# Finer start-up weight loads with their own semaphores, a reordered first channel-major pass, and later issue of the small input loads

A Trainium2 kernel in raw Bass, reviewed for correctness before it was run.

## The reference

~~~python
import math
import jax, jax.numpy as jnp
from jax import lax
import numpy as np
D_MODEL = 1024
BATCH = 1
SEQ = 256
DEPTH = 2
N_MIXERS = 2
N_POOL_LAYERS = (DEPTH + 1) // 2
N_ATTN_LAYERS = DEPTH // 2
POOL_WINDOWS = (2, 4, 8, 16)
N_POOL_GROUPS = len(POOL_WINDOWS)
POOL_GROUP_DIM = D_MODEL // N_POOL_GROUPS
HEAD_DIM = 64
N_Q_HEADS = D_MODEL // HEAD_DIM
N_KV_HEADS = 4
GQA_GROUP = N_Q_HEADS // N_KV_HEADS
WINDOW = 128
BLOCK = 128
ROPE_THETA = 500000.0
ROT_DIM = HEAD_DIM // 4
D_FF = 2816
LN_EPS = 1e-5
DEEPNORM_ALPHA = (2 * DEPTH) ** 0.25
DEEPNORM_BETA = (8 * DEPTH) ** -0.25
NEG_INF = -1e30
kernel_name = "hybrid_pool_swa_sink_macaron_deepnorm"
def layer_norm(x, g, b):
    xf = x.astype(jnp.float32)
    mu = jnp.mean(xf, axis=-1, keepdims=True)
    xc = xf - mu
    var = jnp.mean(xc * xc, axis=-1, keepdims=True)
    y = xc * lax.rsqrt(var + LN_EPS) * g.astype(jnp.float32) + b.astype(jnp.float32)
    return y.astype(x.dtype)
def post_norm(x, sub, g, b):
    return layer_norm(DEEPNORM_ALPHA * x + sub, g, b)
def swiglu(x, w_gate, w_up, w_down):
    h = jax.nn.silu(x @ w_gate) * (x @ w_up)
    return h @ w_down
def pool_mixer(x, w, b, scale):
    B, S, D = x.shape
    xf = x.astype(jnp.float32)
    cs = jnp.pad(jnp.cumsum(xf, axis=1), ((0, 0), (1, 0), (0, 0)))
    csg = cs.reshape(B, S + 1, N_POOL_GROUPS, POOL_GROUP_DIM)
    t = jnp.arange(S)
    means = []
    for g, win in enumerate(POOL_WINDOWS):
        lo = jnp.maximum(t + 1 - win, 0)
        cnt = jnp.minimum(t + 1, win).astype(jnp.float32)
        seg = csg[:, 1:, g] - csg[:, lo, g]
        means.append(seg / cnt[None, :, None])
    pooled = jnp.stack(means, axis=2)
    u = (pooled - xf.reshape(B, S, N_POOL_GROUPS, POOL_GROUP_DIM)).astype(x.dtype)
    y = jnp.einsum('bsgc,gcd->bsgd', u, w).reshape(B, S, D) + b
    return y * scale
def rotary_tables(positions):
    inv_freq = ROPE_THETA ** (-jnp.arange(0, ROT_DIM, 2, dtype=jnp.float32) / ROT_DIM)
    ang = positions.astype(jnp.float32)[..., None] * inv_freq
    return jnp.cos(ang)[:, :, None, :], jnp.sin(ang)[:, :, None, :]
def apply_partial_rotary(t, cos, sin):
    tf = t.astype(jnp.float32)
    half = ROT_DIM // 2
    t1 = tf[..., :half]
    t2 = tf[..., half:ROT_DIM]
    rot = jnp.concatenate([t1 * cos - t2 * sin, t2 * cos + t1 * sin], axis=-1)
    return jnp.concatenate([rot, tf[..., ROT_DIM:]], axis=-1).astype(t.dtype)
def swa_sink_attention(x, cos, sin, w_qkv, b_qkv, sinks, w_o, b_o):
    B, S, D = x.shape
    nb = S // BLOCK
    qkv = x @ w_qkv + b_qkv
    q, k, v = jnp.split(qkv, [N_Q_HEADS * HEAD_DIM, (N_Q_HEADS + N_KV_HEADS) * HEAD_DIM], axis=-1)
    q = apply_partial_rotary(q.reshape(B, S, N_Q_HEADS, HEAD_DIM), cos, sin)
    k = apply_partial_rotary(k.reshape(B, S, N_KV_HEADS, HEAD_DIM), cos, sin)
    v = v.reshape(B, S, N_KV_HEADS, HEAD_DIM)
    q = q.reshape(B, nb, BLOCK, N_KV_HEADS, GQA_GROUP, HEAD_DIM)
    def band(t):
        t = t.reshape(B, nb, BLOCK, N_KV_HEADS, HEAD_DIM)
        prev = jnp.pad(t[:, :-1], ((0, 0), (1, 0), (0, 0), (0, 0), (0, 0)))
        return jnp.concatenate([prev, t], axis=2)
    kb, vb = band(k), band(v)
    s = jnp.einsum('bnqkgd,bnskd->bkgnqs', q, kb).astype(jnp.float32) * (HEAD_DIM ** -0.5)
    qi = jnp.arange(BLOCK)[:, None] + BLOCK
    kj = jnp.arange(2 * BLOCK)[None, :]
    diff = qi - kj
    in_win = (diff >= 0) & (diff < WINDOW)
    key_pos = jnp.arange(nb)[:, None, None] * BLOCK - BLOCK + kj[None]
    valid = in_win[None] & (key_pos >= 0)
    s = jnp.where(valid, s, NEG_INF)
    sink = sinks.astype(jnp.float32).reshape(N_KV_HEADS, GQA_GROUP)[None, :, :, None, None, None]
    m = jnp.maximum(jnp.max(s, axis=-1, keepdims=True), sink)
    p = jnp.exp(s - m)
    denom = jnp.sum(p, axis=-1, keepdims=True) + jnp.exp(sink - m)
    p = (p / denom).astype(x.dtype)
    o = jnp.einsum('bkgnqs,bnskd->bnqkgd', p, vb).reshape(B, S, N_Q_HEADS * HEAD_DIM)
    return o @ w_o + b_o
def setup_inputs(seed: int = 0) -> dict:
    key = jax.random.key(seed)
    ks = jax.random.split(key, 16)
    f32 = jnp.float32
    D, F = D_MODEL, D_FF
    QKV = (N_Q_HEADS + 2 * N_KV_HEADS) * HEAD_DIM
    x = jax.random.normal(ks[0], (BATCH, SEQ, D), f32)
    offs = jax.random.randint(ks[1], (BATCH, 1), 0, 1024, dtype=jnp.int32)
    positions = jnp.arange(SEQ, dtype=jnp.int32)[None, :] + offs
    ln_g = 1.0 + 0.02 * jax.random.normal(ks[2], (DEPTH, 3, D), f32)
    ln_b = 0.02 * jax.random.normal(ks[3], (DEPTH, 3, D), f32)
    ffn_w_gate = jax.random.normal(ks[4], (DEPTH, 2, D, F), f32) * D ** -0.5
    ffn_w_up = jax.random.normal(ks[5], (DEPTH, 2, D, F), f32) * D ** -0.5
    ffn_w_down = jax.random.normal(ks[6], (DEPTH, 2, F, D), f32) * (F ** -0.5 * DEEPNORM_BETA)
    pool_w = jax.random.normal(ks[7], (N_POOL_LAYERS, N_POOL_GROUPS, POOL_GROUP_DIM, POOL_GROUP_DIM), f32) * (POOL_GROUP_DIM ** -0.5 * DEEPNORM_BETA)
    pool_b = 0.01 * jax.random.normal(ks[8], (N_POOL_LAYERS, D), f32)
    pool_scale = 1.0 + 0.1 * jax.random.normal(ks[9], (N_POOL_LAYERS, D), f32)
    attn_w_qkv = jax.random.normal(ks[10], (N_ATTN_LAYERS, D, QKV), f32) * D ** -0.5
    attn_b_qkv = 0.01 * jax.random.normal(ks[11], (N_ATTN_LAYERS, QKV), f32)
    attn_sinks = 0.5 * jax.random.normal(ks[12], (N_ATTN_LAYERS, N_Q_HEADS), f32)
    attn_w_o = jax.random.normal(ks[13], (N_ATTN_LAYERS, N_Q_HEADS * HEAD_DIM, D), f32) * ((N_Q_HEADS * HEAD_DIM) ** -0.5 * DEEPNORM_BETA)
    attn_b_o = 0.01 * jax.random.normal(ks[14], (N_ATTN_LAYERS, D), f32)
    return {"x": x, "positions": positions, "ln_g": ln_g, "ln_b": ln_b,
            "ffn_w_gate": ffn_w_gate, "ffn_w_up": ffn_w_up, "ffn_w_down": ffn_w_down,
            "pool_w": pool_w, "pool_b": pool_b, "pool_scale": pool_scale,
            "attn_w_qkv": attn_w_qkv, "attn_b_qkv": attn_b_qkv, "attn_sinks": attn_sinks,
            "attn_w_o": attn_w_o, "attn_b_o": attn_b_o}
def reference(x, positions, ln_g, ln_b, ffn_w_gate, ffn_w_up, ffn_w_down,
              pool_w, pool_b, pool_scale,
              attn_w_qkv, attn_b_qkv, attn_sinks, attn_w_o, attn_b_o):
    cos, sin = rotary_tables(positions)
    for i in range(DEPTH):
        x = post_norm(x, 0.5 * swiglu(x, ffn_w_gate[i, 0], ffn_w_up[i, 0], ffn_w_down[i, 0]), ln_g[i, 0], ln_b[i, 0])
        j = i // N_MIXERS
        if i % N_MIXERS == 0:
            mix = pool_mixer(x, pool_w[j], pool_b[j], pool_scale[j])
        else:
            mix = swa_sink_attention(x, cos, sin, attn_w_qkv[j], attn_b_qkv[j], attn_sinks[j], attn_w_o[j], attn_b_o[j])
        x = post_norm(x, mix, ln_g[i, 1], ln_b[i, 1])
        x = post_norm(x, 0.5 * swiglu(x, ffn_w_gate[i, 1], ffn_w_up[i, 1], ffn_w_down[i, 1]), ln_g[i, 2], ln_b[i, 2])
    return x
_drawn_inputs = setup_inputs
def setup_inputs(seed=0):
    import zlib
    import numpy as np
    out = dict(_drawn_inputs(seed))
    spreads = {}
    factors = {'pool_b': 8.0, 'attn_b_qkv': 8.0, 'attn_sinks': 8.0, 'attn_b_o': 8.0}
    for name, (base, spread) in spreads.items():
        noise = np.random.default_rng([zlib.crc32(name.encode()), seed]).standard_normal(out[name].shape)
        drawn = base * np.exp(spread * noise) if base else spread * noise
        out[name] = __import__('jax').numpy.asarray(drawn.astype(out[name].dtype))
    for name, factor in factors.items():
        out[name] = (out[name] * factor).astype(out[name].dtype)
    return out
~~~

## The kernel before

This version passed the check below.

Parts that the change does not touch are left out, as marked.

~~~python
import math
from contextlib import ExitStack
import numpy as np
import concourse.bass as bass
from concourse import mybir
P = 128
D = 1024
S = 256
F = 2816
KT = D // P
TT = S // P
UNITS = F // P
FFNS = 4
HD = 64
NQ = 16
NKV = 4
ROT = 16
HALF = ROT // 2
THETA = 500000.0
WINDOWS = (2, 4, 8, 16)
GC = D // len(WINDOWS)
ALPHA = 4.0 ** 0.25
EPS = 1e-5
SCALE = HD ** -0.5
NEG = -1e30
LAST = 3
QKV_UNITS = 6
POOL_UNITS = 2
WO_UNITS = 8
RAW_UNITS = 1
FIRST = 2
DIRECT = (0, 1, UNITS - 1)
WIDE = UNITS - len(DIRECT)
G0 = [0, UNITS, 2 * UNITS, 3 * UNITS + QKV_UNITS]
D0 = [0, UNITS + POOL_UNITS, 2 * UNITS + POOL_UNITS, 3 * UNITS + POOL_UNITS + WO_UNITS]
G_QKV = 3 * UNITS
D_POOL = UNITS
D_WO = 3 * UNITS + POOL_UNITS
X0 = [g - RAW_UNITS for g in G0]
X_QKV = G_QKV - RAW_UNITS
EXTRA = 2
G_SLOTS = 3
D_SLOTS = 4
T_EVENT = {1: 1, 2: 2, 3: 3, 4: 4}
SQUARED = {1: 1, 2: 1, 3: 1, 4: 1, 5: 0}
FFN_NORM = [0, 2, 3, 5]
FFN_EVENT = [0, 1, 2, 4]
QKV_EVENT = 3
def trunk_kernel(nc, x, positions, ln_g, ln_b, w_gate, w_up, w_down, pool_w, pool_b, pool_scale,
# ... lines 50 to 53 left out
    ALU = mybir.AluOpType
    ACT = mybir.ActivationFunctionType
    AX = mybir.AxisListType
    with ExitStack() as ctx:
        def sb(name, shape, dt=f32):
            return ctx.enter_context(nc.sbuf_tensor(name, shape, dt))
        def sem(name):
            return ctx.enter_context(nc.semaphore(name))
# ... lines 62 to 66 left out
        d_lo = sb("d_lo", [P, D_SLOTS, 1024], f32r)
        xT = sb("xT", [P, KT, 2, S], f32r)
        xT_hi, xT_lo = xT[:, :, 0, :], xT[:, :, 1, :]
        hT_hi = sb("hT_hi", [P, D_SLOTS, S], f32r)
        hT_lo = sb("hT_lo", [P, D_SLOTS, S], f32r)
        xn = sb("xn", [P, TT, D])
        q_sb = sb("q_sb", [P, TT, 512])
        kx = sb("kx", [P, 1024 + 256 + P])
        gu = sb("gu", [P, 2, 2, S])
# ... lines 76 to 78 left out
        aux = sb("aux", [P, 1536])
        cst = sb("cst", [P, 4, P])
        stats = sb("stats", [P, 2, 6])
        sums = sb("sums", [P, 2])
        mv = sb("mv", [P, 2, 2])
        rstd = sb("rstd", [P, 2, 2])
        mhalf = sb("mhalf", [P, 1])
        pos_i = sb("pos_i", [P, TT], i32)
        ang = sb("ang", [P, 8, TT, HALF])
        invf = sb("invf", [P, HALF])
        rot = sb("rot", [P, TT, 3, HALF])
        sinkb = sb("sinkb", [P, NQ])
        sm = sb("sm", [P, 2, 6, 4])
        vd = sb("vd", [P, TT, NKV, HD])
        qT = sb("qT", [P, KT, S])
        kT = sb("kT", [P, NKV, S])
        band = qT[:, :, :].rearrange("p k s -> p (k s)")[:, 0:4 * 384].rearrange("p (g c) -> p g c", g=4)
        xf = qT[:, :, :].rearrange("p k s -> p (k s)").rearrange("p (t k s) -> p t k s", t=TT, k=KT)
        uT = [v.rearrange("p (k s) -> p k s", k=KT) for v in (q_sb[:, :, :].rearrange("p t c -> p (t c)"), kT[:, :, :].rearrange("p g s -> p (g s)"))]
        centred = q_sb[:, :, :].rearrange("p t c -> p (t c)")
        squares_out = gu[:, :, :, :].rearrange("p u a s -> p (u a s)")
        pool_s = q_sb[:, :, :].rearrange("p t c -> p (t c)")
        pool_bs = kT[:, :, :].rearrange("p g s -> p (g s)")
        kd = kx[:, 0:1024].rearrange("p (t g e d) -> p t g e d", t=TT, g=NKV, e=2)
        sc = [gu[:, :, :, :].rearrange("p u a s -> p (u a s)")[:, 0:4 * (P + 1)].rearrange("p (h j) -> p h j", h=4),
              hf_sink[:, :].rearrange("p (h j) -> p h j", h=4)]
        pT0 = kx[:, 0:512].rearrange("p (h q) -> p h q", h=4)
        pT1 = gb[:, 1, :].rearrange("p (b h q) -> p b h q", b=2, h=4)
        ps = ctx.enter_context(nc.psum_tensor("ps", [P, 8, 512], f32))
        ACC = [[ps[:, 2 * t + h, :] for h in range(2)] for t in range(TT)]
        WORK = 4
        g_in = [sem("g_in0"), sem("g_in1")]
        unit0_in = [sem("gate_low_k_in"), sem("gate_high_k_in"), sem("unit0_down_in")]
        d_in = [sem("d_in0"), sem("d_in1")]
        g_hi_done = sem("g_hi_done")
        g_lo_done = sem("g_lo_done")
        d_hi_done = sem("d_hi_done")
        d_lo_done = sem("d_lo_done")
        d_scaled = sem("pool_weights_scaled")
        bias_done = sem("pool_bias_done")
        g_used = sem("g_used")
        d_used = sem("d_used")
        low_done = sem("gate_up_low_read")
        gu_done = sem("gate_up_read")
        silu_done = sem("silu_done")
# ... lines 124 to 133 left out
        tr_done = sem("tr_done")
        xf_lo_done = sem("xf_lo_done")
        xf_up_done = sem("xf_up_done")
        x_hi_done = sem("x_hi_done")
        x_lo_done = sem("x_lo_done")
# ... lines 139 to 141 left out
        x_in = [sem("x_in0"), sem("x_in1")]
        small_in = sem("small_in")
        band_in = sem("band_in")
        scale_in = sem("ln_scale_in")
# ... lines 146 to 150 left out
        ident_in = sem("ident_in")
        cst_in = sem("cst_in")
        consts = sem("consts")
        zeros_done = sem("zeros_done")
# ... lines 155 to 166 left out
        m_done = sem("m_done")
        e_done = sem("e_done")
        p_done = sem("p_done")
        pT_ps = sem("pT_ps")
        pT_a = sem("pT_a")
        pT_v = sem("pT_v")
        oT_ps = sem("oT_ps")
        oT_hi_done = sem("oT_hi_done")
        oT_lo_done = sem("oT_lo_done")
        y_done = sem("y_done")
        out_done = sem("out_done")
        WO_AT = ((), (), (2, 3), (), (4, 5), (6,), (7,), ())
        TASKS = [(g, n) for g in range(NKV) for n in range(TT)]
        def ln_scale(n):
            return aux[:, 0:D] if n == 1 else gb[:, 0, :]
        def ln_offset(n):
            return kx[:, 0:D] if n == 1 else aux[:, 0:D] if n == 4 else gb[:, 1, :]
        def square_count(n):
            return sum(m <= n for m in SQUARED)
        def d_count(E):
            return E - (POOL_UNITS if E > D_POOL else 0)
        def pool_raw(j):
            return raw_d[:, (D_POOL // 2) % 2, j, :]
        def after(eng, s, value):
            if not isinstance(value, int) or value > 0:
                eng.wait_ge(s, value)
        def raw_unit(G, half):
            c = raw_g[:, (G // 2) % 2, half, :].rearrange("p (k f) -> p k f", k=KT)
            return c[:, :, (G % 2) * P:(G % 2 + 1) * P]
        def raw_qkv(G, half):
            return raw_g[:, (G // 2) % 2, G % 2, half * 1024:(half + 1) * 1024].rearrange("p (k f) -> p k f", k=KT)
        def g_slot(f, u):
            if f is None:
# ... lines 200 to 215 left out
        def g_half(buf, slot, half):
            return buf[:, slot, half * 1024:(half + 1) * 1024].rearrange("p (k f) -> p k f", k=KT)
        def split_unit(f, u):
            return (X_QKV + u, G_QKV + u, raw_qkv) if f is None else (X0[f] + u, G0[f] + u, raw_unit)
        def unit_bank(u, m):
            return ps[:, WORK + 2 * (u % 2) + m, :]
        def x_bank(e, t, q):
# ... lines 223 to 228 left out
        def _(sp):
            gate_v = w_gate.rearrange("l i (k p) f -> (l i) p k f", p=P)
            up_v = w_up.rearrange("l i (k p) f -> (l i) p k f", p=P)
            down_v = w_down.rearrange("l i (u p) d -> (l i) p u d", p=P)
            qkv_v = w_qkv[0].rearrange("(k p) c -> p k c", p=P)
            wo_v = w_o[0].rearrange("(u p) d -> p u d", p=P)
            pool_v = pool_w[0].rearrange("g (k p) d -> p k g d", p=P)
            def load_gate_up(f, c, it=0):
                C = G0[f] // 2 + c
                if f == 0 and c == 2:
                    sp.wait_ge(g_used, RAW_UNITS)
                if f > 0 or c >= 2:
                    sp.wait_ge(g_lo_done, 2 * (X0[f] + 2 * c - 2) + 8 * it)
                dst = raw_g[:, C % 2, :, :].rearrange("p m (k f) -> p m k f", k=KT)
                for m, w in enumerate((gate_v, up_v)):
                    sp.dma_start(dst[:, m], w[f, :, :, bass.ds(2 * P * c + 4 * P * it, 2 * P)]).then_inc(g_in[C % 2], 16)
            def load_down(f, c, it=0):
                E = D0[f] // 2 + c
                after(sp, d_lo_done, d_count(2 * (E - 1)) + 4 * it)
                if E == D_POOL // 2 + 2:
                    sp.wait_ge(acc_done, 8)
                for m in range(2):
                    sp.dma_start(raw_d[:, E % 2, m, :], down_v[f, :, bass.ds(2 * c + m + 4 * it, 1), :].rearrange("p a d -> p (a d)")).then_inc(d_in[E % 2], 16)
            def load_d(E, srcs):
                after(sp, d_lo_done, d_count(2 * (E - 1)))
                for m, src in enumerate(srcs):
                    dst = raw_d[:, E % 2, m, :]
                    sp.dma_start(dst.rearrange("p (g d) -> p g d", g=4) if len(src.shape) == 3 else dst, src).then_inc(d_in[E % 2], 16)
            def load_first(m, half, s):
                dst = raw_g[:, 0, m, :].rearrange("p (k f) -> p k f", k=KT)
                ks = slice(4 * half, 4 * half + 4)
                sp.dma_start(dst[:, ks, :], (gate_v, up_v)[m][0, :, ks, 0:2 * P]).then_inc(s, 16)
            for t in range(TT):
                sp.dma_start(xn[:, t, :], x[0, t * P:(t + 1) * P, :]).then_inc(x_in[t], 16)
                load_first(0, t, unit0_in[t])
            for half in range(2):
                load_first(1, half, g_in[0])
            sp.dma_start(raw_d[:, 0, 0, :], down_v[0, :, 0, :]).then_inc(unit0_in[2], 16)
            load_gate_up(0, 1)
            for h in range(2):
                sp.dma_start(raw_d[:, 0, 1, 512 * h:512 * (h + 1)], down_v[0, :, 1, 512 * h:512 * (h + 1)]).then_inc(d_in[0], 16)
            load_down(0, 1)
            for f in range(FFNS):
                if f > 0:
                    for c in range(1 if f == 3 else 0, 2):
                        load_gate_up(f, c)
                    for c in range(2):
                        load_down(f, c)
                load_gate_up(f, 2)
                load_down(f, 2)
                with sp.Fori(0, (UNITS // 2 - 3) // 2) as it:
                    for c in range(3, 5):
                        load_gate_up(f, c, it)
                        load_down(f, c, it)
                if f == 0:
                    load_d(D_POOL // 2, [pool_v[:, k] for k in range(2)])
                if f == 2:
                    for i, j in enumerate((2, 0, 1)):
                        C = G_QKV // 2 + i
                        sp.wait_ge(g_lo_done, 2 * (X_QKV - 2 + 2 * i))
                        for m in range(2):
                            sp.dma_start(raw_g[:, C % 2, m, :].rearrange("p (k c) -> p k c", k=4),
                                         qkv_v[:, 4 * m:4 * m + 4, 512 * j:512 * (j + 1)]).then_inc(g_in[C % 2], 16)
                        if i < 2:
                            load_d(D_WO // 2 + i, [wo_v[:, 2 * i + m] for m in range(2)])
                    for i in range(2, 4):
                        load_d(D_WO // 2 + i, [wo_v[:, 2 * i + m] for m in range(2)])
                        if i == 2:
                            load_gate_up(3, 0)
            for t in range(TT):
                for h in range(2):
                    sp.wait_ge(y_done, 2 * t + h + 1)
                    sp.dma_start(out[0, t * P:(t + 1) * P, 512 * h:512 * (h + 1)], xn[:, t, 512 * h:512 * (h + 1)]).then_inc(out_done, 16)
            sp.wait_ge(out_done, 64)
        @block.gpsimd
        def _(gp):
# ... lines 305 to 309 left out
            gp.dma_start(band[:, :, :], bands.rearrange("g p c -> p g c")).then_inc(band_in, 16)
            gp.dma_start(pool_s, pool_scale[0:1, :].to_broadcast([P, D])).then_inc(aux_in, 16)
            gp.dma_start(pool_bs, pool_b[0:1, :].to_broadcast([P, D])).then_inc(aux_in, 16)
            def load_scale(n):
                gp.dma_start(ln_scale(n), ln_g[n // 3, n % 3:n % 3 + 1, :].to_broadcast([P, D])).then_inc(scale_in, 16)
            def load_offset(n):
                gp.dma_start(ln_offset(n), ln_b[n // 3, n % 3:n % 3 + 1, :].to_broadcast([P, D])).then_inc(offset_in, 16)
            def low_half(f, u, half):
                X, G, src = split_unit(f, u)
                gp.wait_ge(g_hi_done, 2 * X + half + 1)
                gp.wait_ge(g_lo_done, 2 * X + half)
                gp.tensor_tensor(g_half(g_lo, g_slot(f, u), half), src(G, half), g_half(g_hi, g_slot(f, u), half).bitcast(f32),
                                 ALU.subtract).then_inc(g_lo_done, 1)
            def attention_pool():
                gp.dma_start(gb[:, 0, :], b_o[0:1, :].to_broadcast([P, D])).then_inc(b_o_in, 16)
                sink(0)
                sink(1)
# ... lines 327 to 334 left out
            def sink(i):
                g = TASKS[i][0]
                if i == 0:
                    gp.wait_ge(small_in, 32)
                    gp.wait_ge(h_lo_done, 3 * UNITS)
                elif i > 1:
                    gp.wait_ge(e_done, i - 1)
                gp.tensor_copy(sc[i % 2][:, :, P].rearrange("p (e a) -> p e a", e=2),
                               sinkb[:, 4 * g:4 * g + 4].rearrange("p (a e) -> p e a", e=2)).then_inc(sink_in, 1)
            load_scale(0)
            load_offset(0)
# ... lines 346 to 358 left out
            for n in range(6):
# ... lines 360 to 367 left out
                elif n == 2:
                    gp.dma_start(aux[:, 0:1536], b_qkv[0:1, :].to_broadcast([P, 1536])).then_inc(aux_in, 16)
                elif n == 4:
                    attention_pool()
# ... lines 372 to 445 left out
                    wo_split(k)
                if i in (3, 4):
                    g_split(3, 0, halves=(i - 3,))
            g_split(3, 1)
            o_hi(len(TASKS) - 1)
            act.activation(sm[:, 0, 5, 0:1], mhalf[:, :], ACT.Silu)
        @block.scalar
        def _(act):
            def g_split(f, u, it=0, halves=(0, 1)):
                X, G, src = split_unit(f, u)
                if halves[0] == 0:
                    if f == 0 and u == 1:
                        act.wait_ge(unit0_in[0], 16)
                        act.wait_ge(unit0_in[1], 16)
                    else:
                        act.wait_ge(g_in[(G // 2) % 2], 32 * (G // 4 + 1) + 32 * it)
                    if f is None:
                        after(act, g_used, G_QKV + (-1, -2, 0, 1, 3, 4)[u])
                    elif f == 0:
                        after(act, g_used, 0 if u < 3 else G - 1 + 4 * it)
                    else:
                        after(act, g_used, G0[f] + ((-1, -2, 0, 2) if f == 2 else (-1, 0, 0, 2))[u] if u < 4 else G - 1 + 4 * it)
                for half in halves:
                    if f == 0 and u == 1 and half == 1:
                        act.wait_ge(g_in[0], 32)
                    act.activation(g_half(g_hi, g_slot(f, u), half), src(G, half), ACT.Copy).then_inc(g_hi_done, 1)
            def d_split(E, it=0):
                if E == 0:
                    act.wait_ge(unit0_in[2], 16)
                else:
                    act.wait_ge(d_in[(E // 2) % 2], 32 * (E // 4 + 1) + 32 * it)
                after(act, d_used, E - D_SLOTS + 1 + 4 * it)
                act.activation(d_hi[:, E % D_SLOTS, :], raw_d[:, (E // 2) % 2, E % 2, :], ACT.Copy).then_inc(d_hi_done, 1)
            def silu_of(f, u, it=0):
                if u in DIRECT:
                    act.wait_ge(g_used, G0[f] + u + 1)
                    gate = unit_bank(u, 0)[:, 0:S]
                else:
                    act.wait_ge(gu_done, WIDE * f + u - FIRST + 1 + 4 * it)
                    gate = gu[:, u % 2, 0, :]
                act.activation(gu[:, u % 2, 0, :], gate, ACT.Silu).then_inc(silu_done, 1)
# ... lines 487 to 493 left out
            def unit(f, u, it=0):
# ... lines 495 to 499 left out
                    silu_of(f, u, it)
                    for a in ahead[0:1]:
                        g_split(*a, halves=(1,))
                else:
                    silu_of(f, u, it)
                    for a in ahead[0:1]:
                        g_split(*a)
                h_hi_of(f, u, it)
                if f == 0 and u == 0:
                    g_split(0, FIRST)
                if u + 1 < UNITS:
                    d_split(D0[f] + u + 1, it)
                if f == 0 and u == UNITS - 2:
                    g_split(1, 0)
                if f in (1, 2) and u == UNITS - 2:
                    g_split(*next_first(f, 1), halves=(0,))
                if f < 3 and u == UNITS - 1:
                    g_split(*next_first(f, 1), halves=(0, 1)[f > 0:])
            def silu_tokens(f, t):
                act.wait_ge(*((tokens_done, f) if t == 0 else (g_used, G0[f] + 2)))
                act.activation(gu[:, t, 0, :].rearrange("p (u f) -> p u f", u=2), tokens_bank(t)[:, :, 0, :], ACT.Silu).then_inc(silu_done, 1)
            def first_units(f):
                d_split(D0[f])
                d_split(D0[f] + 1)
                silu_tokens(f, 1)
                g_split(f, 3, halves=(0,))
                act.wait_ge(hT_ps, 2 * f)
                slot = D0[f] % D_SLOTS
                act.activation(hT_hi[:, slot:slot + 2, :], hT_bank(), ACT.Copy).then_inc(h_hi_done, 2)
                g_split(f, 3, halves=(1,))
                d_split(D0[f] + 2)
            def squares(n):
                t = SQUARED[n]
                act.wait_ge(mean_done, square_count(n))
                act.activation(squares_out, xn[:, t, :], ACT.Square, bias=mv[:, t, 1:2], scale=1.0 / 32,
                               accum_out=rstd[:, t, 0:1]).then_inc(var_done, 1)
            def channel_major(e, between=None):
                for t in range(TT):
                    if e == 0:
                        act.wait_ge(tr_done, 2 * t + 2)
                        act.activation(xf[:, t, 4:8, :], x_bank(0, t, 1).rearrange("p (k s) -> p k s", k=4), ACT.Copy).then_inc(xf_up_done, 1)
                    for q in range(2):
                        if e == 0 and q == 0:
                            act.wait_ge(xf_lo_done, t + 1)
                        act.wait_ge(tr_done, 4 * e + 2 * t + q + 1)
                        act.activation(xT_hi[:, 4 * q:4 * q + 4, t * P:(t + 1) * P], x_bank(e, t, q).rearrange("p (k s) -> p k s", k=4),
                                       ACT.Copy).then_inc(x_hi_done, 1)
                    if t == 0 and between:
                        between()
            def enter(f):
                def between():
                    g_split(f, FIRST, halves=(0,))
                    squares(FFN_EVENT[f])
                    g_split(f, FIRST, halves=(1,))
                channel_major(FFN_EVENT[f], between)
                silu_tokens(f, 0)
            act.dma_start(cst[:, 0, :], masks[0]).then_inc(ident_in, 16)
            act.wait_ge(consts, 1)
            act.activation(sm[:, 0, 0, 0:1], mhalf[:, :], ACT.Silu)
            channel_major(0)
            act.dma_start(pos_i[:, :], positions[0].rearrange("(t p) -> p t", p=P), allow_slow_non_contiguous=True).then_inc(small_in, 16)
            act.dma_start(sinkb[:, :], sinks[0:1, :].to_broadcast([P, NQ])).then_inc(small_in, 16)
            act.dma_start(cst[:, 1:4, :], masks[1:4].rearrange("m p q -> p m q")).then_inc(cst_in, 16)
            for f in range(FFNS):
                if f == 0:
                    g_split(0, 1)
                    d_split(D0[0])
                else:
                    first_units(f)
                for u in range(2 if f > 0 else 0, 4):
                    unit(f, u)
                if f == 0:
                    act.wait_ge(ang_done, 1)
                    act.activation(rot[:, :, 1, :], ang[:, 0], ACT.Sin)
                    act.activation(rot[:, :, 0, :], ang[:, 1], ACT.Sin).then_inc(sin_done, 1)
# ... lines 575 to 579 left out
                if f == 0:
                    act.wait_ge(d_scaled, POOL_UNITS)
                    for t in range(TT):
                        for c in range(2):
                            act.wait_ge(u_done, 2 * t + c + 1)
# ... lines 585 to 595 left out
        def rotary_tables(dve, link):
            dve.wait_ge(small_in, 32)
            dve.wait_ge(consts, 1)
            turn, parts = 2.0 * math.pi, []
            for i in range(4):
                grid = 2.0 ** (9 + 11 * i)
                part = math.floor(turn * grid) / grid if i < 3 else float(np.float32(turn))
                parts.append(part)
                turn -= part
            A = [ang[:, i] for i in range(8)]
            magic = 1.5 * 2.0 ** 23
# ... lines 607 to 623 left out
        def attention_dve(dve, link, g_split, d_split, residual_bias):
# ... lines 625 to 661 left out
            def maxima(i):
                s = sc[i % 2]
                dve.wait_ge(s_sb, i + 1)
                dve.wait_ge(sink_in, i + 1)
                dve.tensor_reduce(sm[:, i % 2, 1, :], s[:, :, :], axis=AX.X, op=ALU.max, negate=True).then_inc(m_done, 1)
            def probabilities(i):
                st = sm[:, i % 2]
                dve.wait_ge(e_done, i + 1)
                link(dve.reciprocal(st[:, 0, :], st[:, 3, :]))
                dve.tensor_tensor(sc[i % 2][:, :, 0:P], sc[i % 2][:, :, 0:P], st[:, 0, :].rearrange("p (h a) -> p h a", a=1).to_broadcast([P, 4, P]), ALU.mult).then_inc(p_done, 1)
            def pT_masked(i):
                if TASKS[i][1] == 1:
                    dve.wait_ge(pT_ps, i + 1)
                    src = ps[:, WORK + 2, :].rearrange("p (h q) -> p h q", h=4)
                    dve.tensor_tensor(pT1[:, 1], src, cst[:, 3:4, :].to_broadcast([P, 4, P]), ALU.mult)
                    dve.tensor_tensor(pT1[:, 0], src, prevT[:, :, :].to_broadcast([P, 4, P]), ALU.mult).then_inc(pT_v, 1)
            def o_lo(i):
                g, n = TASKS[i]
# ... lines 680 to 685 left out
            dve.wait_ge(aux_in, 48)
            dve.wait_ge(cst_in, 16)
            dve.wait_ge(x_lo_done, 4 * QKV_EVENT + 4)
            link(dve.tensor_scalar(prevT[:, 0, :], cst[:, 3, :], -1.0, 1.0, ALU.mult, ALU.add))
# ... lines 690 to 737 left out
        def _(dve):
# ... lines 739 to 745 left out
            def g_split(f, u, it=0, halves=(0, 1)):
                X, G, src = split_unit(f, u)
                for half in halves:
                    dve.wait_ge(g_hi_done, 2 * X + half + 1 + 8 * it)
                    dve.tensor_tensor(g_half(g_lo, g_slot(f, u), half), src(G, half), g_half(g_hi, g_slot(f, u), half).bitcast(f32), ALU.subtract).then_inc(g_lo_done, 1)
            def d_split(E, it=0):
                dve.wait_ge(d_hi_done, d_count(E) + 1 + 4 * it)
                dve.tensor_tensor(d_lo[:, E % D_SLOTS, :], raw_d[:, (E // 2) % 2, E % 2, :], d_hi[:, E % D_SLOTS, :].bitcast(f32), ALU.subtract).then_inc(d_lo_done, 1)
            def gate_up_sum(f, u, it=0):
                dve.wait_ge(low_done, WIDE * f + u - FIRST + 1 + 4 * it)
# ... lines 756 to 809 left out
            HALVES = [slice(512 * h, 512 * (h + 1)) for h in range(2)]
# ... lines 811 to 885 left out
            for t in range(TT):
                dve.wait_ge(tr_done, 2 * t + 1)
                dve.tensor_copy(xf[:, t, 0:4, :], x_bank(0, t, 0).rearrange("p (k s) -> p k s", k=4)).then_inc(xf_lo_done, 1)
            for t in range(TT):
                x_lo(0, t)
# ... lines 891 to 951 left out
        def attention_pe(pe, three, down, transposes, last_down):
            ident = cst[:, 0, :]
            e = QKV_EVENT
            def qkv(c, half, t, used=False, part=None, d_counted=False, lows=range(4)):
                X, slot = X_QKV + 2 * c + half, g_slot(None, 2 * c + half)
                bank = ps[:, (2 * c + t) % 4, :]
                tok = slice(t * P, (t + 1) * P)
                if part != 1:
# ... lines 960 to 963 left out
                    for j in range(4):
                        if t == 0 and j % 2 == 0:
                            pe.wait_ge(g_lo_done, 2 * X + j // 2 + 1)
                        w_hi, w_lo = (b[:, slot, 512 * j:512 * (j + 1)] for b in (g_hi, g_lo))
                        k = 4 * half + j
# ... lines 969 to 1013 left out
            def values(i):
# ... lines 1015 to 1026 left out
                last.then_inc(oT_ps, 1)
            def wo(k, ts=(0, 1), hs=(0, 1)):
                if ts[0] == 0:
                    pe.wait_ge(oT_lo_done, 2 * (k // 2) + (2 if ts[-1] == 1 else 1))
                    if k == 0:
                        pe.wait_ge(qkT_done, 6)
# ... lines 1033 to 1041 left out
            transposes(e, 1)
            qkv(0, 1, 0, part=1, lows=range(2, 4)).then_inc(qkv_done, 1)
            qkv(0, 0, 1).then_inc(g_used, 1)
            qkv(0, 1, 1).then_inc(qkv_done, 1)
# ... lines 1046 to 1056 left out
            scores(1)
            qkv(2, 1, 0, part=0)
            probs_T(0)
            scores(2)
            qkv(2, 1, 0, part=1).then_inc(qkv_done, 1)
            values(0)
            scores(3)
# ... lines 1064 to 1086 left out
                    wo(5, (0,))
            wo(5, (1,))
            for h in range(2):
                for k in range(6, 8 - h):
                    wo(k, (1,), hs=(h,))
        @block.tensor
        def _(pe):
            ident = cst[:, 0, :]
            def three(out_, l_hi, l_lo, r_hi, r_lo, start, stop):
                pe.matmul(out_, l_hi, r_hi, start=start, stop=False)
                pe.matmul(out_, l_hi, r_lo, start=False, stop=False)
                return pe.matmul(out_, l_lo, r_hi, start=False, stop=stop)
            def raw_gate(half, ts):
                pe.wait_ge(unit0_in[half], 16)
                for t in ts:
                    pe.wait_ge((xf_lo_done, xf_up_done)[half], t + 1)
                tok = slice(ts[0] * P, (ts[-1] + 1) * P)
                for k in range(4 * half, 4 * half + 4):
                    pe.matmul(unit_bank(0, 0)[:, tok], raw_unit(0, 0)[:, k, :], xf[:, ts[0]:ts[-1] + 1, k, :], start=k == 0 and ts[0] == 0, stop=k == KT - 1)
            def raw_up():
                pe.wait_ge(g_in[0], 32)
                for k in range(KT):
                    last = pe.matmul(unit_bank(0, 1)[:, 0:S], raw_unit(0, 1)[:, k, :], xf[:, :, k, :], start=k == 0, stop=k == KT - 1)
                last.then_inc(g_used, 1)
            def gate_up_tokens(f, t, part=None):
                e, first = FFN_EVENT[f], g_slot(f, 0)
                out_, tok = ps[:, WORK + 2 + t, :], slice(t * P, (t + 1) * P)
                w_hi, w_lo = (b[:, first:EXTRA + 1:EXTRA - first, :].rearrange("p u (m k f) -> p u m k f", m=2, k=KT) for b in (g_hi, g_lo))
                if t == 0 and part == 0:
                    pe.wait_ge(g_lo_done, 2 * (X0[f] + 2))
                for k in range(KT if part != 1 else 0):
                    if k % 4 == 0:
                        pe.wait_ge(x_hi_done, 4 * e + 2 * t + k // 4 + 1)
                    ins = pe.matmul(out_, xT_hi[:, k, tok], w_hi[:, :, :, k, :], start=k == 0, stop=False)
                    if f > 1 and t == 0 and k == 0:
                        ins.then_inc(d_used, 1)
                    pe.matmul(out_, xT_hi[:, k, tok], w_lo[:, :, :, k, :], start=False, stop=False)
                for k in range((KT - 2) * (part == 1), KT - 2 * (part == 0)):
                    if k % 4 == 0:
                        pe.wait_ge(x_lo_done, 4 * e + 2 * t + k // 4 + 1)
                    last = pe.matmul(out_, xT_lo[:, k, tok], w_hi[:, :, :, k, :], start=False, stop=k == KT - 1)
                if part == 1:
                    last.then_inc(tokens_done, 1)
                elif t == 1:
                    last.then_inc(g_used, 2)
            def h_transposes(f, t):
                pe.wait_ge(hf_done, UNITS * f + t + 1)
                for u in range(2):
                    last = pe.transpose(hT_bank()[:, u, t * P:(t + 1) * P], hf[:, t, u * P:(u + 1) * P], ident)
                last.then_inc(hT_ps, 1)
            def gate_up(f, u, it=0, ms=(0, 1)):
                X, slot = X0[f] + u, g_slot(f, u)
                if (f, u) != (0, 1):
                    pe.wait_ge(g_lo_done, 2 * X + 2 + 8 * it)
                    pe.wait_ge(hf_done, UNITS * f + u - 1 + 4 * it)
                for m in ms:
                    if (f, u) == (0, 1):
                        pe.wait_ge(g_lo_done, m + 1)
                    for k in range(KT):
                        w_hi, w_lo = g_half(g_hi, slot, m)[:, k, :], g_half(g_lo, slot, m)[:, k, :]
                        bank = unit_bank(u, m)
                        if u in DIRECT:
                            last = three(bank[:, 0:S], w_hi, w_lo, xT_hi[:, k, :], xT_lo[:, k, :], k == 0, k == KT - 1)
                            continue
                        if k == 0:
                            pe.matmul(bank, w_hi, xT[:, k, :, :], start=True, stop=False)
                        last = pe.matmul(bank[:, S:2 * S], w_lo, xT_hi[:, k, :], start=False, stop=False)
                        if k > 0:
                            last = pe.matmul(bank, w_hi, xT[:, k, :, :], start=False, stop=k == KT - 1)
                if ms[-1] == 1:
                    last.then_inc(g_used, 1)
            def down(E, l_hi, l_lo, ts, first, final, it=0, hs=(0, 1)):
                if ts[0] == 0:
                    pe.wait_ge(d_lo_done, d_count(E) + 1 + 4 * it)
                for t in ts:
                    for h in hs:
                        w_hi, w_lo = (b[:, E % D_SLOTS, 512 * h:512 * (h + 1)] for b in (d_hi, d_lo))
                        tok = slice(t * P, (t + 1) * P)
                        last = three(ACC[t][h], l_hi[:, tok], l_lo[:, tok], w_hi, w_lo, first, final)
                        if final:
                            last.then_inc(acc_done, 1)
                if not final and ts[-1] == TT - 1 and hs[-1] == 1:
                    last.then_inc(d_used, 1)
            def ffn_down(f, u, ts=(0, 1), it=0, hs=(0, 1)):
                if ts[0] == 0:
                    pe.wait_ge(h_lo_done, UNITS * f + u + 1 + 4 * it)
                if u == 0:
                    pe.wait_ge(x_lo_done, 4 * FFN_EVENT[f] + 4)
                E = D0[f] + u
                final = u == UNITS - 1
                down(E, hT_hi[:, E % D_SLOTS, :], hT_lo[:, E % D_SLOTS, :], ts, u == 0, final, it, hs)
            def last_down(f):
                ffn_down(f, UNITS - 1, (1,), hs=(1,))
# ... lines 1180 to 1188 left out
            for i in range(8):
                pe.matmul(unit_bank(0, 1)[:, 0:P], hf_sink[:, 0:P], hf_sink[:, P:2 * P], start=True, stop=True)
            pe.wait_ge(ident_in, 16)
            for f in range(FFNS):
                e = FFN_EVENT[f]
                transposes(e, 0, used=(0, 2, 0, 0)[f])
                if f == 1:
                    pool_maps(pe, 1, (3,))
                elif f == 2:
                    last_down(1)
                elif f == 3:
                    down(D_WO + 7, xT_hi[:, 7, :], xT_lo[:, 7, :], (1,), False, True, hs=(1,))
                if f == 0:
                    raw_gate(0, (0,))
                    transposes(e, 1)
                    raw_gate(0, (1,))
                    raw_gate(1, (0, 1))
                    raw_up()
                    pe.wait_ge(x_lo_done, 4)
                    gate_up(0, 1)
                    ffn_down(0, 0)
                    gate_up(0, 2)
                else:
                    gate_up_tokens(f, 0, part=0)
                    transposes(e, 1)
                    gate_up_tokens(f, 0, part=1)
                    gate_up_tokens(f, 1)
                    h_transposes(f, 0)
                    gate_up(f, 2, ms=(0,))
# ... lines 1218 to 1244 left out
_INS = ["x", "positions", "ln_g", "ln_b", "ffn_w_gate", "ffn_w_up", "ffn_w_down", "pool_w", "pool_b", "pool_scale",
# ... lines 1246 to 1258 left out
def kernel(**inputs):
# ... lines 1260 to 1264 left out
    for name, a in named:
        a = np.ascontiguousarray(a)
        arrays[f"in_{name}"] = a
        args.append(nc.dram_tensor(f"in_{name}", a.shape, mybir.dt.from_np(a.dtype), kind="ExternalInput").ap())
    args.append(nc.dram_tensor("out_y", (1, S, D), mybir.dt.float32, kind="ExternalOutput").ap())
# ... lines 1270 to 1273 left out
~~~

## The change

The change shortens the start of the first feed-forward layer. Both token tiles of `x` are queued first. The first gate weights then arrive in three pieces along the contraction, each with its own semaphore, and the second gate block gets a semaphore apart from the up weights, so the tensor engine and the weight splits can start on partial data. The scalar engine makes both upper halves of `xf` before it rounds any of `x`, the raw gate product covers all 256 tokens per matmul, and the position, sink and mask loads move behind unit 0 to leave the early DMA time to the weights.

~~~diff
--- before.py
+++ after.py
@@ -107,9 +107,10 @@
         ps = ctx.enter_context(nc.psum_tensor("ps", [P, 8, 512], f32))
         ACC = [[ps[:, 2 * t + h, :] for h in range(2)] for t in range(TT)]
         WORK = 4
         g_in = [sem("g_in0"), sem("g_in1")]
-        unit0_in = [sem("gate_low_k_in"), sem("gate_high_k_in"), sem("unit0_down_in")]
+        unit0_in = [sem("unit0_down_in")]
+        gate_in = [sem("first_gate_k01_in"), sem("first_gate_k23_in"), sem("first_gate_k47_in"), sem("second_gate_in")]
         d_in = [sem("d_in0"), sem("d_in1")]
         g_hi_done = sem("g_hi_done")
         g_lo_done = sem("g_lo_done")
         d_hi_done = sem("d_hi_done")
@@ -175,8 +176,9 @@
         oT_lo_done = sem("oT_lo_done")
         y_done = sem("y_done")
         out_done = sem("out_done")
         WO_AT = ((), (), (2, 3), (), (4, 5), (6,), (7,), ())
+        K_PARTS, K_HALVES = ((0, 2), (2, 4), (4, 8)), ((0, 4), (4, 8))
         TASKS = [(g, n) for g in range(NKV) for n in range(TT)]
         def ln_scale(n):
             return aux[:, 0:D] if n == 1 else gb[:, 0, :]
         def ln_offset(n):
@@ -253,19 +255,22 @@
                 after(sp, d_lo_done, d_count(2 * (E - 1)))
                 for m, src in enumerate(srcs):
                     dst = raw_d[:, E % 2, m, :]
                     sp.dma_start(dst.rearrange("p (g d) -> p g d", g=4) if len(src.shape) == 3 else dst, src).then_inc(d_in[E % 2], 16)
-            def load_first(m, half, s):
+            def load_first(m, k0, k1, s):
                 dst = raw_g[:, 0, m, :].rearrange("p (k f) -> p k f", k=KT)
-                ks = slice(4 * half, 4 * half + 4)
-                sp.dma_start(dst[:, ks, :], (gate_v, up_v)[m][0, :, ks, 0:2 * P]).then_inc(s, 16)
+                sp.dma_start(dst[:, k0:k1, :], (gate_v, up_v)[m][0, :, k0:k1, 0:2 * P]).then_inc(s, 16)
             for t in range(TT):
                 sp.dma_start(xn[:, t, :], x[0, t * P:(t + 1) * P, :]).then_inc(x_in[t], 16)
-                load_first(0, t, unit0_in[t])
-            for half in range(2):
-                load_first(1, half, g_in[0])
-            sp.dma_start(raw_d[:, 0, 0, :], down_v[0, :, 0, :]).then_inc(unit0_in[2], 16)
-            load_gate_up(0, 1)
+            for part in range(3):
+                load_first(0, *K_PARTS[part], gate_in[part])
+            for part in range(2):
+                load_first(1, *K_HALVES[part], g_in[0])
+            sp.dma_start(raw_d[:, 0, 0, :], down_v[0, :, 0, :]).then_inc(unit0_in[0], 16)
+            second = raw_g[:, 1, :, :].rearrange("p m (k f) -> p m k f", k=KT)
+            sp.dma_start(second[:, 0], gate_v[0, :, :, 2 * P:4 * P]).then_inc(gate_in[3], 16)
+            for k0, k1 in K_HALVES:
+                sp.dma_start(second[:, 1, k0:k1, :], up_v[0, :, k0:k1, 2 * P:4 * P]).then_inc(g_in[1], 16)
             for h in range(2):
                 sp.dma_start(raw_d[:, 0, 1, 512 * h:512 * (h + 1)], down_v[0, :, 1, 512 * h:512 * (h + 1)]).then_inc(d_in[0], 16)
             load_down(0, 1)
             for f in range(FFNS):
@@ -454,10 +459,12 @@
             def g_split(f, u, it=0, halves=(0, 1)):
                 X, G, src = split_unit(f, u)
                 if halves[0] == 0:
                     if f == 0 and u == 1:
-                        act.wait_ge(unit0_in[0], 16)
-                        act.wait_ge(unit0_in[1], 16)
+                        for s in gate_in[0:3]:
+                            act.wait_ge(s, 16)
+                    elif f == 0 and u == 2:
+                        act.wait_ge(gate_in[3], 16)
                     else:
                         act.wait_ge(g_in[(G // 2) % 2], 32 * (G // 4 + 1) + 32 * it)
                     if f is None:
                         after(act, g_used, G_QKV + (-1, -2, 0, 1, 3, 4)[u])
@@ -465,14 +472,14 @@
                         after(act, g_used, 0 if u < 3 else G - 1 + 4 * it)
                     else:
                         after(act, g_used, G0[f] + ((-1, -2, 0, 2) if f == 2 else (-1, 0, 0, 2))[u] if u < 4 else G - 1 + 4 * it)
                 for half in halves:
-                    if f == 0 and u == 1 and half == 1:
-                        act.wait_ge(g_in[0], 32)
+                    if f == 0 and u in (1, 2) and half == 1:
+                        act.wait_ge(g_in[u - 1], 32)
                     act.activation(g_half(g_hi, g_slot(f, u), half), src(G, half), ACT.Copy).then_inc(g_hi_done, 1)
             def d_split(E, it=0):
                 if E == 0:
-                    act.wait_ge(unit0_in[2], 16)
+                    act.wait_ge(unit0_in[0], 16)
                 else:
                     act.wait_ge(d_in[(E // 2) % 2], 32 * (E // 4 + 1) + 32 * it)
                 after(act, d_used, E - D_SLOTS + 1 + 4 * it)
                 act.activation(d_hi[:, E % D_SLOTS, :], raw_d[:, (E // 2) % 2, E % 2, :], ACT.Copy).then_inc(d_hi_done, 1)
@@ -508,8 +515,12 @@
                 if f == 0 and u == 0:
                     g_split(0, FIRST)
                 if u + 1 < UNITS:
                     d_split(D0[f] + u + 1, it)
+                if f == 0 and u == 0:
+                    act.dma_start(pos_i[:, :], positions[0].rearrange("(t p) -> p t", p=P), allow_slow_non_contiguous=True).then_inc(small_in, 16)
+                    act.dma_start(sinkb[:, :], sinks[0:1, :].to_broadcast([P, NQ])).then_inc(small_in, 16)
+                    act.dma_start(cst[:, 1:4, :], masks[1:4].rearrange("m p q -> p m q")).then_inc(cst_in, 16)
                 if f == 0 and u == UNITS - 2:
                     g_split(1, 0)
                 if f in (1, 2) and u == UNITS - 2:
                     g_split(*next_first(f, 1), halves=(0,))
@@ -533,12 +544,13 @@
                 act.wait_ge(mean_done, square_count(n))
                 act.activation(squares_out, xn[:, t, :], ACT.Square, bias=mv[:, t, 1:2], scale=1.0 / 32,
                                accum_out=rstd[:, t, 0:1]).then_inc(var_done, 1)
             def channel_major(e, between=None):
-                for t in range(TT):
-                    if e == 0:
+                if e == 0:
+                    for t in range(TT):
                         act.wait_ge(tr_done, 2 * t + 2)
                         act.activation(xf[:, t, 4:8, :], x_bank(0, t, 1).rearrange("p (k s) -> p k s", k=4), ACT.Copy).then_inc(xf_up_done, 1)
+                for t in range(TT):
                     for q in range(2):
                         if e == 0 and q == 0:
                             act.wait_ge(xf_lo_done, t + 1)
                         act.wait_ge(tr_done, 4 * e + 2 * t + q + 1)
@@ -556,11 +568,8 @@
             act.dma_start(cst[:, 0, :], masks[0]).then_inc(ident_in, 16)
             act.wait_ge(consts, 1)
             act.activation(sm[:, 0, 0, 0:1], mhalf[:, :], ACT.Silu)
             channel_major(0)
-            act.dma_start(pos_i[:, :], positions[0].rearrange("(t p) -> p t", p=P), allow_slow_non_contiguous=True).then_inc(small_in, 16)
-            act.dma_start(sinkb[:, :], sinks[0:1, :].to_broadcast([P, NQ])).then_inc(small_in, 16)
-            act.dma_start(cst[:, 1:4, :], masks[1:4].rearrange("m p q -> p m q")).then_inc(cst_in, 16)
             for f in range(FFNS):
                 if f == 0:
                     g_split(0, 1)
                     d_split(D0[0])
@@ -1095,15 +1104,15 @@
             def three(out_, l_hi, l_lo, r_hi, r_lo, start, stop):
                 pe.matmul(out_, l_hi, r_hi, start=start, stop=False)
                 pe.matmul(out_, l_hi, r_lo, start=False, stop=False)
                 return pe.matmul(out_, l_lo, r_hi, start=False, stop=stop)
-            def raw_gate(half, ts):
-                pe.wait_ge(unit0_in[half], 16)
-                for t in ts:
-                    pe.wait_ge((xf_lo_done, xf_up_done)[half], t + 1)
-                tok = slice(ts[0] * P, (ts[-1] + 1) * P)
-                for k in range(4 * half, 4 * half + 4):
-                    pe.matmul(unit_bank(0, 0)[:, tok], raw_unit(0, 0)[:, k, :], xf[:, ts[0]:ts[-1] + 1, k, :], start=k == 0 and ts[0] == 0, stop=k == KT - 1)
+            def raw_gate():
+                for part, (k0, k1) in enumerate(K_PARTS):
+                    pe.wait_ge(gate_in[part], 16)
+                    if part != 1:
+                        pe.wait_ge((xf_lo_done, xf_up_done)[k0 // 4], 2)
+                    for k in range(k0, k1):
+                        pe.matmul(unit_bank(0, 0)[:, 0:S], raw_unit(0, 0)[:, k, :], xf[:, :, k, :], start=k == 0, stop=k == KT - 1)
             def raw_up():
                 pe.wait_ge(g_in[0], 32)
                 for k in range(KT):
                     last = pe.matmul(unit_bank(0, 1)[:, 0:S], raw_unit(0, 1)[:, k, :], xf[:, :, k, :], start=k == 0, stop=k == KT - 1)
@@ -1135,14 +1144,15 @@
                     last = pe.transpose(hT_bank()[:, u, t * P:(t + 1) * P], hf[:, t, u * P:(u + 1) * P], ident)
                 last.then_inc(hT_ps, 1)
             def gate_up(f, u, it=0, ms=(0, 1)):
                 X, slot = X0[f] + u, g_slot(f, u)
-                if (f, u) != (0, 1):
+                if f > 0 or u > 2:
                     pe.wait_ge(g_lo_done, 2 * X + 2 + 8 * it)
+                if f > 0 or u > 1:
                     pe.wait_ge(hf_done, UNITS * f + u - 1 + 4 * it)
                 for m in ms:
-                    if (f, u) == (0, 1):
-                        pe.wait_ge(g_lo_done, m + 1)
+                    if f == 0 and u in (1, 2):
+                        pe.wait_ge(g_lo_done, 2 * X + m + 1)
                     for k in range(KT):
                         w_hi, w_lo = g_half(g_hi, slot, m)[:, k, :], g_half(g_lo, slot, m)[:, k, :]
                         bank = unit_bank(u, m)
                         if u in DIRECT:
@@ -1198,12 +1208,10 @@
                     last_down(1)
                 elif f == 3:
                     down(D_WO + 7, xT_hi[:, 7, :], xT_lo[:, 7, :], (1,), False, True, hs=(1,))
                 if f == 0:
-                    raw_gate(0, (0,))
                     transposes(e, 1)
-                    raw_gate(0, (1,))
-                    raw_gate(1, (0, 1))
+                    raw_gate()
                     raw_up()
                     pe.wait_ge(x_lo_done, 4)
                     gate_up(0, 1)
                     ffn_down(0, 0)
~~~

## The check

The check is the build for the chip, then a run in the instruction-level simulator with its race detector on. The run must end, and the outputs must be finite and agree with the reference within bounds. The ways it can end:

A. it passes
B. a data race: two accesses to the same memory (SBUF, PSUM or DRAM) that nothing orders, a PSUM bank conflict among them
C. a semaphore race: a wait that different increments can meet, or an increment or clear that is not ordered with a wait and can change what the wait sees
D. deadlock or hang: instructions wait on each other for ever, whether the build finds the cycle, the simulator stops, or the run times out
E. NaN or inf turns up in an output or on the way
F. wrong values: finite, but they differ from the reference by more than the check allows
G. a read of memory that was never written or still holds another tile's data, or an access out of bounds
H. the build refuses the kernel: no space, an operand or instruction that the hardware rules do not allow, or a check of the builder such as low-precision accumulation
I. the chip stops the program with an error

## The review, before the run

**Load counts.** `g_in[0]` still receives 32 from the two `load_first(1, ...)` pieces. `g_in[1]` previously got 16 + 16 from gate and up of chunk 1. Now it gets 16 + 16 from the two up halves, while the gate goes to `gate_in[3]`. Every later wait, `32 * (G // 4 + 1) + 32 * it`, therefore keeps its meaning: unit 4 needs 64 on `g_in[0]` and unit 6 needs 64 on `g_in[1]`. Each full count needs both DMAs, so no partial set can satisfy it.

**Who reads `raw_g`.**
- Unit 0 gate: `raw_gate` waits `gate_in[part]` before its own k range. The ranges (0,2), (2,4), (4,8) cover eight tiles and match the loads.
- Unit 1: the scalar engine waits all three gate pieces, then `g_in[0]` >= 32 for half 1.
- Unit 2: it waits `gate_in[3]` for half 0 and `g_in[1]` >= 32 for half 1.
- Unit 3 waits only `g_in[1]` >= 32, which no longer counts the gate load. The same engine already passed `gate_in[3]` in `g_split(0, FIRST)` inside unit 0, before unit 3 can be split (`g_used` >= 2), so this holds.
- The low splits wait on `g_hi_done` and inherit the order.

**Reuse of `raw_g`.** Chunk 2 overwrites slot 0 after `g_used` >= 1 (`raw_up`, which follows `raw_gate` on the tensor engine) and `g_lo_done` >= 2 (both halves of unit 1). Chunk 3 waits `g_lo_done` >= 6, which covers units 1 to 3. Both orders include the new semaphores transitively.

**`gate_up(0, 2)`.** Here X = 1, so the waits are 3 for m = 0 and 4 for m = 1. For unit 1, X = 0 gives 1 and 2, as before. The `hf_done` >= 1 wait still precedes the write into bank 4. Half 1 of `g_hi` and `g_lo` is written in columns disjoint from half 0. The value 3 is exact if the halves of unit 2 are produced in order; the vector `g_split` and the ordered wait in `low_half` support that.

**`xf` and PSUM.** `raw_gate` waits `xf_lo_done` >= 2 before k 0 to 3 and `xf_up_done` >= 2 before k 4 to 7. `raw_up` follows in program order. The matmul now writes `[:, 0:S]` with one start at k = 0, the same form as `raw_up`.

Removing the early raw-gate call drops the order "`xf_lo` of tile 0 before `transposes(e, 1)`". The earlier version never ordered the scalar reads of tile 0's banks before those transposes, so the tiles must already use different banks.

The old `xf_up_done` >= 2 also implied that x_hi of tile 0 was done. The tensor engine now writes only banks 4 and 5 until `x_lo_done` >= 4. The first `ffn_down` waits on `x_lo_done` before touching `ACC`, which fits `x_bank` lying there.

**Reordered `channel_major(0)`.** `xf_up` of tile 1 needs `tr_done` >= 4 before x_hi of tile 0. The vector engine already copied `xf_lo` of tile 1 before `x_lo(0, 0)`, so `transposes(e, 1)` cannot depend on `x_lo` of tile 0. x_hi with q = 0 keeps its `xf_lo_done` wait, so no two engines read one bank at once.

**Moved small loads: the place to trust least.** `small_in` now completes only after the scalar engine has passed the waits of h_hi, the unit 2 split and `d_split(1)` in unit 0. `rotary_tables` on the vector engine waits `small_in` >= 32. If it ran before the vector engine's product for unit 0, there would be a cycle. Its call site is not shown. The scalar engine consumes `ang_done` after unit 3, which suggests a call among or after those units. The Pool `sink(0)` waits for three layers, and `cst_in` is waited on in attention. The new DMAs touch no bytes with an earlier user.

**Build and numerics.** Shapes of `second[:, 0]` and `second[:, 1, k0:k1, :]` match their sources. `unit0_in` is reindexed to 0 in both shown uses. There are two more semaphores in total. The arithmetic is unchanged.

Chances: A 83, B 4, C 3, D 6, E 0, F 1, G 1, H 2, I 0.

Forecast: A

## The result

The version passed the check. It also gave the right result on a Trainium2 chip.

## Which parts matter

Each of these was run through the same check:

- the change without its part at lines 257 to 459 (from `def load_first(m, half, s):`) of the kernel before: was refused by the build ("IndexError: list index out of range /   line 1273, in kernel: trunk_kernel(nc, *args) /   line 230, in trunk_kernel: @block.sync")

## Why

The version holds because each split load keeps a wait that needs its full count, and each order the change drops is either restated or was never needed. The check passed, and one chip run gave the right result. Slips below are marked "not run".

**Gate block of chunk 1.** `g_in[1]` used to collect 16 from gate and 16 from up. It now collects 16 from each of the two up halves, so `32 * (G // 4 + 1) + 32 * it` still fits every later chunk. The gate's 16 goes to `gate_in[3]`, and the scalar engine waits for it under `elif f == 0 and u == 2:`.

Unit 3 waits on `g_in[1]` alone, which no longer counts the gate load. The gate columns are covered, since the same engine split unit 2 earlier. `g_hi_done` is counted in that order, because `2 * X + half + 1` gives 3 and 4 for unit 2 and 5 and 6 for unit 3.

**Weight slot of unit 2.** X0[0] is -1, so unit 1 has X = 0 and unit 2 has X = 1. `pe.wait_ge(g_lo_done, 2 * X + m + 1)` gives 1 and 2, then 3 and 4. Half index and `m` name the same block, so 3 means the gate half is split. With the old `m + 1` kept for unit 2, unit 1's increments would already satisfy both waits, and the matmuls could read a slot still being written (not run).

**Reuse of `raw_g`.** Chunk 2 waits for `g_used` >= 1 and `g_lo_done` >= 2. Chunk 3 waits for `g_lo_done` >= 6. Each count implies that the earlier loads of that slot had landed, so no two chunks are in flight on one semaphore.

**Raw gate product.** Part 0 waits for `xf_lo_done` >= 2, part 1 inherits it, and part 2 waits for `xf_up_done` >= 2. One group spans `[:, 0:S]`, with `start=k == 0` once. On the Trainium skill's page "PSUM — Partial Sum Buffer", a starting matmul clears the written bits of the whole bank in the quadrants it writes and overwrites its outputs. A start at each `k0` would therefore lose the earlier pieces (not run).

**Order of `channel_major(0)`.** The scalar engine now waits for `tr_done` >= 4 before any x_hi. No cycle through `x_lo` shows in the vector engine's code, which copies `xf[:, t, 0:4, :]` for both tiles, waiting for `tr_done` >= 3, before `x_lo(0, t)`. So the first half of the second-tile transposes already ran ahead of all `x_lo`; the body of `transposes`, which raises the count to 4, is left out, and the run ended.

The dropped orders, `xf_lo` of tile 0 before `transposes(e, 1)` and x_hi of tile 0 before the upper raw gate, would matter only if `x_bank` shared banks with those writes. Its body is left out; the clean race detector settles it for this program.

**Late small loads.** In code order the scalar engine passes h_hi, the unit 2 split and `d_split` of the next unit before it issues the DMAs for `small_in`. Had `rotary_tables` stood on the vector engine ahead of unit 0's product, the vector engine would wait for `small_in` and the scalar engine, through `h_hi_of`, whose body is left out, presumably for that product (not run). The call site is left out; the run ended, so the cycle is absent.

**The run with a part left out.** Without lines 257 to 459 the build stops with "IndexError: list index out of range" in the sync block. The old `unit0_in[t]` reaches t = 1 while the list now has one entry. This shows that declaration and use must change together. It tests none of the orders above, and no run removes a single wait.

## On a chip

This version also gave the right result on a Trainium2 chip, but nothing shown says how many runs or inputs that covers. DMA completion timing varies on a chip, and the skill's DMA page says only the full count of 16 means that all the data has landed; every new wait shown on a DMA semaphore asks for the full count of the loads on it, so by the code those waits do not lean on arrival order.

## The review in hindsight

The forecast was right. The deciding steps were the count of `g_in[1]` after the gate moved to `gate_in[3]`, the values 3 and 4 for `gate_up(0, 2)`, and the remark that the vector engine copies `xf_lo` of both tiles before `x_lo(0, 0)`, which answers most of the deadlock suspicion on the reordered pass: that copy waits for `tr_done` >= 3, where x_hi now needs 4. It also named the moved small loads as the place to trust least and said that the call site was not visible.

One step is weaker than it reads: "before unit 3 can be split (`g_used` >= 2)". `g_used` reaches 2 when `gate_up(0, 1)` ends, and of the low-split counts that needs only `g_lo_done` 1 and 2, so it does not place the unit 2 split before the unit 3 split. What points to that order, since what `ahead` holds is left out, is the counting of `g_hi_done`: the low splits take 3 and 4 as unit 2 and 5 and 6 as unit 3, which is true only if the scalar engine makes them in that order. The conclusion stands.

## What to carry to other kernels

When one load is split over several semaphores, list every consumer of the old semaphore and find, for each, the wait that now covers each piece; a consumer may rely on an earlier wait by the same engine. Recompute the partial counts with the real unit index, because a wait left at an earlier unit's value can be met before the later unit's data is ready. When a list of semaphores is shortened, change every index into it too: the run with the old load code was refused by the build.
